# A change to a kernel

A Trainium2 kernel in raw Bass. Each change is traced through the code before it is run; then its result is given, and at the end why.

## The inputs

From the reference program:

~~~python
D_MODEL = 1024
BATCH = 1
SEQ = 256
DEPTH = 2
GRID_W = 64
CTX_LEN = 256
A_HEADS = 8
A_KV_HEADS = 2
A_HEAD_DIM = 64
ROPE_THETA = 10000.0
Q_BLOCK = 128
B_HEADS = 4
B_HEAD_DIM = 128
B_CHUNK = 128
B_CONV = 3
POOL_WINDOWS = (2, 4, 8, 16)
POOL_GROUP = D_MODEL // 4
N_EXPERTS = 16
EC_FACTOR = 2
D_EXPERT = 1024
NORM_EPS = 1e-6
A_Q = A_HEADS * A_HEAD_DIM
A_KV = A_KV_HEADS * A_HEAD_DIM
B_W = B_HEADS * B_HEAD_DIM
N_GATES = 2 * 2 * B_HEADS
EVEN_IN = A_Q + 2 * A_KV + 4 * B_W + N_GATES
MIX_W = A_Q + B_W
EVEN_SPLITS = (A_Q, A_Q + A_KV, A_Q + 2 * A_KV, A_Q + 2 * A_KV + B_W, A_Q + 2 * A_KV + 2 * B_W,
               A_Q + 2 * A_KV + 3 * B_W, A_Q + 2 * A_KV + 4 * B_W)
N_EVEN = (DEPTH + 1) // 2
N_ODD = DEPTH // 2
CHUNK = 64
D_FF = 2816
A_HEADS_2 = 4
A_QK_DIM = 64
A_V_DIM = 2 * A_QK_DIM
A_WIDTH = A_HEADS_2 * A_V_DIM
A_COLS = 3 * A_WIDTH
B_HEAD_DIM_2 = 64
B_WIDTH = D_MODEL - A_WIDTH
B_HEADS_2 = B_WIDTH // B_HEAD_DIM_2
B_DECAY_RANK = 64
B_A_RANK = 64
def setup_inputs(seed=0):
    out = dict(first_inputs(seed))
    for name, value in second_inputs(seed + 1).items():
        if name != "x":
            out[name + "_2"] = value
    return out
def setup_inputs(seed=0):
    import zlib
    import numpy as np
    out = dict(_drawn_inputs(seed))
    spreads = {}
    factors = {'g_norm1': 3.933,
     'g_qnorm': 8.0,
     'g_knorm': 8.0,
     'g_hnorm': 5.078,
     'rwkv_w_up_2': 8.0,
     'g_norm2': 4.744}
    for name, (base, spread) in spreads.items():
        noise = np.random.default_rng([zlib.crc32(name.encode()), seed]).standard_normal(out[name].shape)
        drawn = base * np.exp(spread * noise) if base else spread * noise
        out[name] = __import__('jax').numpy.asarray(drawn.astype(out[name].dtype))
    for name, factor in factors.items():
        out[name] = (out[name] * factor).astype(out[name].dtype)
    return out
~~~

## The kernel

This version passes the check below. Parts that the changes do not touch are left out, as marked.

~~~python
from contextlib import ExitStack
import numpy as np
import concourse.bass as bass
from concourse import mybir
F32 = mybir.dt.float32
F32R = mybir.dt.float32r
U32 = mybir.dt.uint32
ALU = mybir.AluOpType
ACT = mybir.ActivationFunctionType
AX = mybir.AxisListType.X
D = 1024
T = 256
EPS = 1e-6
SLOT = 4096
NEG = 1e30
# ... lines 16 to 20 left out
    at, n = {}, 0
    for name, k in (("cc", 16), ("g1", 16), ("g2", 16), ("bm", 96), ("nrm", 48), ("conv", 24), ("bgate", 1),
                    ("mu", 14), ("vec", 28)):
        at[name] = n
        n += k
    return at, n
def shape_constants():
# ... lines 28 to 43 left out
    rows = (np.arange(256) // 64).astype(f)
# ... lines 45 to 74 left out
    bias = np.where(allowed[None], -slopes[:, None, None] * np.abs(t[:, None] - t[None, :])[None], -NEG).astype(f)
# ... lines 76 to 93 left out
class Events:
    def __init__(self, nc, ctx):
        self.nc, self.ctx = nc, ctx
        self.sems, self.count, self.total, self.value = {}, {}, {}, {}
# ... lines 98 to 101 left out
    def up(self, name, *key, by=1):
        self.count[name] = self.count.get(name, 0) + by
        if key:
            assert not self.total or self.value[(name, *key)] == (name, self.count[name]), (name, key)
            self.value[(name, *key)] = (name, self.count[name])
        return self.sem(name), by
    def alias(self, name, *key):
        self.value[key] = (name, self.count[name])
    def at(self, *key):
        name, n = self.value.get(key, (None, 0))
        assert name or not self.total, key
        return (self.sem(name), n) if name else None
    def last(self, name):
        n = self.count.get(name, 0)
        return (self.sem(name), n) if n else None
    def end(self, *names):
        return [(self.sem(n), self.total[n]) for n in names if n in self.total]
# ... lines 119 to 123 left out
    def wait_ge(self, *events):
        need = {}
        for sem, n in (x for x in events if x is not None):
            if n > self.seen.get(sem.num, 0):
                need[sem.num] = (sem, max(n, need.get(sem.num, (sem, 0))[1]))
        for num, (sem, n) in need.items():
            self.e.wait_ge(sem, n)
            self.seen[num] = n
# ... lines 132 to 136 left out
class Psum:
    def __init__(self, ps):
        self.ps, self.bank = ps, {}
# ... lines 140 to 142 left out
    def take(self, ids, key, *freed):
        n = self.turn.get(ids, 0)
        self.turn[ids] = n + 1
        b = ids[n % len(ids)]
        self.bank[key] = b
        before = self.freed.get(b, ())
        self.freed[b] = freed
        return self.ps[:, b, :], before
    def of(self, *key):
        return self.ps[:, self.bank.get(key, 0), :]
class Ring:
    def __init__(self, tiles, E):
        self.tiles, self.E = tiles, E
# ... lines 156 to 158 left out
        self.turn, self.before = {}, {}
    def take(self, ids, name):
        n = self.turn.get(ids, 0)
        self.turn[ids] = n + 1
        i = ids[n % len(ids)]
        self.slot[name] = i
        before = self.before.get(i)
        self.before[i] = name
        return self.tiles[i], before, f"slot{i}"
    def of(self, name):
        return self.tiles[self.slot.get(name, 0)]
# ... lines 170 to 174 left out
    def at(self, name, at, shape, dt=F32):
        self.names[name] = self.names.get(name, 0) + 1
        if self.names[name] > 1:
            name = f"{name}{self.names[name]}"
        n = int(np.prod(shape))
        a = self.nc.alloc_sbuf_tensor_at(name, [128, n], dt, offset=self.base + 4 * at)[:, :]
        axes = "abcdef"[:len(shape)]
        if len(shape) > 1:
            a = a.rearrange(f"p ({' '.join(axes)}) -> p {' '.join(axes)}", **dict(zip(axes[:-1], shape[:-1])))
        return a
    def take(self, name, *shape, dt=F32):
        self.top = -(-self.top // 8) * 8
        a = self.at(name, self.top, shape, dt)
        self.top += int(np.prod(shape))
        assert self.top <= self.n, (name, self.top, self.n)
        return a
def mm(e, out, pairs, start=True, stop=True):
    n = len(pairs)
    for i, (l, r) in enumerate(pairs):
        ins = e.matmul(out, l, r, start=start and i == 0, stop=stop and i == n - 1, skip_group_check=True)
    return ins
# ... lines 196 to 212 left out
def every8(a, k):
    return a.rearrange("p (q k) -> p k q", k=8)[:, k, :]
def halves(a):
    return [a[:, 0, :], a[:, 1, :]]
def heads4(a):
    return a.rearrange("p (h d) -> p h d", h=4)
class Shared:
    def __init__(self, nc, ctx, I, out):
        self.nc, self.I, self.out = nc, I, out
        self.E = Events(nc, ctx)
        base = -(-nc.sbuf_base // 32) * 32
        ctx.enter_context(nc.sbuf_tensor("slab", [128, 53200 + 8], F32))
# ... lines 225 to 228 left out
        self.M = Memory(nc, base + 4 * 6 * SLOT, 53200 - 6 * SLOT)
        self.extra = self.M.n - 2 * SLOT
        self.R = Ring([ring[:, i, :] for i in range(6)] + [self.M.at(f"ring{i}", self.extra + i * SLOT, (SLOT,)) for i in range(2)], self.E)
        self.ps = ctx.enter_context(nc.psum_tensor("ps", [128, 8, 512], F32))
        self.B = Psum(self.ps)
        M = self.M
        self.X = M.take("X", 2, D)
# ... lines 236 to 238 left out
        M.top = -(-M.top // 8) * 8
        self.base_tile = k
        self.ident, self.iota = k[:, 0:128], k[:, 128:384]
        self.iota_p = [k[:, 384:385], k[:, 385:386]]
        self.eps, self.eps_ln, self.onecol = k[:, 386:387], k[:, 387:388], k[:, 388:389]
        self.bones, self.ones = k[:, 400:528], k[:, 656:784]
        self.keep = M.top
        self.router = [M.take(f"router{i}", 8, 16) for i in range(2)]
        self.gate = M.take("gate", 2, D)
        self.colm = [M.take(f"colm{i}", 48, 2) for i in range(2)]
        self.AC = [M.take(f"AC{i}", 2, 8, 2) for i in range(2)]
        self.at_pr = M.top
        self.PR = M.take("mod_rows", 2, 512)
# ... lines 252 to 257 stand in the diff
    def restart(self):
        self.E.restart()
# ... lines 260 to 268 left out
    def act_rms(self, a, w, sem, key, src, junk, st, n, *ready):
        E = self.E
        w.wait_ge(*ready)
        a.activation(junk, src, ACT.Square, accum_out=st[:, 0:1]).then_inc(*E.up(sem))
        w.wait_ge(E.last(sem))
        a.activation(st[:, 1:2], st[:, 0:1], ACT.Sqrt, scale=1.0 / n, bias=self.eps).then_inc(*E.up(sem, "root", *key))
    def dve_rms(self, v, w, sem, key, root, out, src, st, *ready):
        E = self.E
        w.wait_ge(root)
        v.reciprocal(st[:, 1:2], st[:, 1:2]).then_inc(*E.up(sem))
        w.wait_ge(E.last(sem), *ready)
        v.tensor_scalar(out, src, st[:, 1:2], None, ALU.mult).then_inc(*E.up(sem, "normed", *key))
    def pe_columns(self, e, w, sem, key, rows, nk, ids, evac, *ready, first=0, of=lambda a, k: a[:, k * 128:(k + 1) * 128]):
        E = self.E
        for kc in range(first, nk, 2):
            ps, free = self.B.take(ids, (sem, "col", *key, kc), (evac[kc // 2 % 2], "col", *key, kc))
            w.wait_ge(*(E.at(*f) for f in free), *ready)
            for u in range(2):
                for tt in range(2):
                    ins = e.transpose(ps[:, (2 * u + tt) * 128:(2 * u + tt + 1) * 128],
                                      of(rows[tt], kc + u), self.ident)
            ins.then_inc(*E.up(sem, "col", *key, kc))
    def dve_columns(self, v, w, sem, key, dst, pe, scale=None, shift=None, nk=8, off=0):
        E = self.E
        for kc in range(0, nk, 4):
            ps = self.B.of(pe, "col", *key, kc)
            w.wait_ge(E.at(pe, "col", *key, kc))
            if scale is None:
                v.tensor_copy(dst[:, kc:kc + 2, off:off + 256], ps.rearrange("p (a b) -> p a b", a=2)).then_inc(*E.up(sem, "col", *key, kc))
                continue
            for u in range(2):
                ins = v.tensor_scalar(dst[:, kc + u, off:off + 256], ps[:, u * 256:(u + 1) * 256], scale(kc + u), shift(kc + u),
                                      ALU.mult, ALU.add)
            ins.then_inc(*E.up(sem, "col", *key, kc))
    def act_columns(self, a, w, sem, key, dst, pe, scale=None, shift=None, nk=8, off=0):
        E = self.E
        for kc in range(2, nk, 4):
            ps = self.B.of(pe, "col", *key, kc)
            w.wait_ge(E.at(pe, "col", *key, kc))
            if scale is None:
                a.activation(dst[:, kc:kc + 2, off:off + 256], ps.rearrange("p (a b) -> p a b", a=2), ACT.Copy).then_inc(
                    *E.up(sem, "col", *key, kc))
                continue
            for u in range(2):
                ins = a.activation(dst[:, kc + u, off:off + 256], ps[:, u * 256:(u + 1) * 256], ACT.Identity,
                                   scale=scale(kc + u), bias=shift(kc + u))
            ins.then_inc(*E.up(sem, "col", *key, kc))
    def columns_done(self, dve, act, key, nk=8):
        return [self.E.at((dve, act)[kc // 2 % 2], "col", *key, kc) for kc in range(0, nk, 2)]
    def act_column_parts(self, a, w, sem, key, hi, pe, scale):
        E = self.E
# ... lines 320 to 326 left out
        E = self.E
# ... lines 328 to 336 left out
class Seam:
    Y_BANKS = (4, 6)
    def __init__(self, S):
        self.S = S
        M = S.M
# ... lines 342 to 347 left out
        self.st = M.take("seam_st", 2, 16)
        self.at_h = M.top
# ... lines 350 to 352 left out
        E = self.S.E
# ... lines 354 to 365 left out
        S, E, st = self.S, self.S.E, self.st[:, t, 8 * (what == "pre"):8 * (what == "pre") + 8]
# ... lines 367 to 375 left out
        S, E = self.S, self.S.E
# ... lines 377 to 379 left out
        S = self.S
        self.act_sums(a, w, "pre", n, t, 1.0 / D, S.eps, lambda hf: S.X[:, t, self.half(hf)], lambda hf: [self.S.E.at(*x(t, hf))])
    def act_high(self, a, w, n, t, at):
        S, E, B = self.S, self.S.E, self.S.B
        for k in range(8):
            ps = B.of("seam", n, t, k // 2)
            w.wait_ge(E.at("seam_pe", "col", n, t, k // 2))
            a.activation(self.HH[:, k, 128 * t:128 * t + 128], ps[:, 128 * (k % 2):128 * (k % 2) + 128], ACT.Copy,
                         scale=S.col("nrm", 1, 8 * at + k)).then_inc(*E.up("seam_act", "high", n, t, k))
    def x_of(self, n):
        return lambda t, hf: ("seam_dve", "x", n, t, hf)
# ... lines 391 to 405 left out
        E = self.S.E
# ... lines 407 to 411 left out
        S, E, st = self.S, self.S.E, self.st[:, t, 4:5]
# ... lines 413 to 419 left out
        S, E, st = self.S, self.S.E, self.st[:, t, 12:13]
# ... lines 421 to 425 left out
        S, E, B = self.S, self.S.E, self.S.B
# ... lines 427 to 444 left out
        S = self.S
# ... lines 446 to 451 left out
    def pe(self, e, w, n, t):
        S, E, B = self.S, self.S.E, self.S.B
        for pair in range(4):
            ps, free = B.take((0, 1, 2, 3), ("seam", n, t, pair), ("seam_dve", "low", n, t, 2 * pair + 1))
            w.wait_ge(*(E.at(*f) for f in free), E.at("seam_dve", "diagonal", n, t))
            for q in range(2):
                k = 2 * pair + q
                ins = e.matmul(ps[:, 128 * q:128 * q + 128], S.X[:, t, 128 * k:128 * k + 128], self.DG[:, t, :], start=True, stop=True,
                               skip_group_check=True)
            ins.then_inc(*E.up("seam_pe", "col", n, t, pair))
    def pe_rows(self, e, w, n, t, out, wh, wl):
        E, r = self.S.E, slice(128 * t, 128 * t + 128)
# ... lines 464 to 471 left out
class Parts:
    def __init__(self, S, buffers, loads):
        self.S, self.buffers = S, buffers
        self.names, self.n = [x[0] for x in loads], {x[0]: x[1] for x in loads}
        self.high, self.before, last = {}, {}, {}
        for at, (name, _, allowed) in enumerate(loads):
# ... lines 478 to 481 left out
        for at, name in enumerate(self.names):
# ... lines 483 to 488 left out
        S, n = self.S, self.n[name]
        return S.R.of(name)[:, 0:n], self.buffers[self.high[name]][:, 0:n], S.ring_r[:, S.R.slot.get(name, 0), 0:n]
    def of(self, name, k):
        _, hi, lo = self.views(name)
        return hi.rearrange("p (k n) -> p k n", k=k), lo.rearrange("p (k n) -> p k n", k=k)
    def ready(self, name):
        return self.S.E.at("split_dve", name, 1)
    def act(self, a, w, name):
        E = self.S.E
        s, hi, _ = self.views(name)
        n, before = self.n[name], self.before[name]
# ... lines 500 to 504 left out
        E = self.S.E
# ... lines 506 to 519 left out
def sp_columns(S, sp, w, ids, name, W, c0, n):
    s, before, sem = S.R.take(ids, name)
# ... lines 522 to 525 left out
def sp_neighbours(S, sp, w, ids, name, W, k0):
    s, before, sem = S.R.take(ids, name)
# ... lines 528 to 530 left out
def sp_rows(S, sp, w, ids, name, W, k0, nk):
    s, before, sem = S.R.take(ids, name)
# ... lines 533 to 538 left out
        self.S = S
    def sp(self, sp, w):
        S, E = self.S, self.S.E
# ... lines 542 to 544 left out
        S, E = self.S, self.S.E
# ... lines 546 to 552 left out
    def pool(self, g, w):
        S, E = self.S, self.S.E
        at = S.col_at["g2"]
        for i in range(2):
            for k in range(8):
                c = at + 8 * i + k
                g.dma_start(S.g2[16 * k:16 * k + 16, i, :], S.I["vc"][:, c:c + 1].rearrange("(a b) c -> a (b c)", b=8),
                            allow_slow_non_contiguous=True).then_inc(*E.up("second", by=16))
            g.dma_start(S.b2[:, i, :, :], S.I["b_mod"][i:i + 1, 3072:5120].rearrange("a (w p k) -> (a p) w k", w=2, k=8)).then_inc(*E.up("second", by=16))
    def dve(self, v, w):
        S, E = self.S, self.S.E
        w.wait_ge(*E.end("const"))
        v.memset(S.sc, 0.0).then_inc(*E.up("mod_dve", "zero"))
        v.tensor_reduce(S.pick, S.ident.rearrange("p (j c) -> p c j", j=4)[:, 0:2, :], AX, ALU.add).then_inc(*E.up("mod_dve", "pick"))
class Modulation:
    SECOND = (6, 7, 8, 9)
    def __init__(self, S):
        self.S = S
# ... lines 571 to 574 left out
        S, E = self.S, self.S.E
        i, blk = self.blocks[n]
        ps, free = S.B.take(ids, ("mod", n), ("mod_dve", "column", n))
# ... lines 578 to 586 left out
        S, E = self.S, self.S.E
        blk = self.blocks[n][1]
        ps, row = S.B.of("mod", n), S.PR[:, n % 2, :]
# ... lines 590 to 598 left out
        S, E = self.S, self.S.E
        i, blk = self.blocks[n]
        ps = S.B.of("mod", n)
# ... lines 602 to 611 left out
        E = self.S.E
# ... lines 613 to 617 left out
        S, E = self.S, self.S.E
# ... lines 619 to 623 left out
        S, E = self.S, self.S.E
# ... lines 625 to 629 left out
    def pe_gate(self, e, w, i, which, ids, *ready, by=None):
        S, E = self.S, self.S.E
        for hf in range(2):
            ps, free = S.B.take(ids, ("gate", i, which, hf), by[hf] if by else ((f"mod_act", f"mod_dve")[hf], "gate", i, which))
            w.wait_ge(*(E.at(*f) for f in free), *ready)
            for q in range(4):
                t = 24 * which + 16 + 4 * hf + q
                ins = e.matmul(ps[:, 128 * q:128 * q + 128], S.colm[i][:, t, 0:1].broadcast_to([128, 128]), S.ident, start=True, stop=True,
                               skip_group_check=True)
            ins.then_inc(*E.up("mod_pe", "gate", i, which, hf))
    def act_gate(self, a, w, i, which):
        S, E = self.S, self.S.E
        w.wait_ge(E.at("mod_pe", "gate", i, which, 0))
        a.activation(S.gate[:, which, 0:512], S.B.of("gate", i, which, 0), ACT.Copy).then_inc(*E.up("mod_act", "gate", i, which))
    def dve_gate(self, v, w, i, which):
        S, E = self.S, self.S.E
        w.wait_ge(E.at("mod_pe", "gate", i, which, 1))
        v.tensor_copy(S.gate[:, which, 512:1024], S.B.of("gate", i, which, 1)).then_inc(*E.up("mod_dve", "gate", i, which))
# ... lines 648 to 658 left out
    def pe_rest(self, e, w):
        E = self.S.E
        rest = self.rest()
        for at in range(len(rest) + 1):
# ... lines 663 to 667 left out
                w.wait_ge(E.at("mod_act", "row", n))
                self.pe_sums(e, n)
            yield
# ... lines 671 to 676 stand in the diff
            if at:
                self.dve_column(v, w, rest[at - 1][0])
            yield
        for which in range(2):
            self.dve_gate(v, w, 0, which)
            yield
# ... lines 683 to 689 stand in the diff
        for n, _ in self.rest():
            w.wait_ge(E.at("mod_pe", "product", n), E.at("mod_pe", "turned", n - 2))
            a.activation(S.PR[:, n % 2, :], S.B.of("mod", n), ACT.Copy).then_inc(*E.up("mod_act", "row", n))
# ... lines 693 to 700 left out
class Even:
    SLOTS = (0, 1, 2)
    def __init__(self, S, mod):
        self.S, self.mod = S, mod
        M = S.M
        self.top = M.top
        self.stat = M.take("ev_stat", 96)
# ... lines 708 to 721 left out
        M.top = -(-M.top // 8) * 8
# ... lines 723 to 725 left out
        self.HT = self.QK
        at2 = M.top
        self.XN, self.CTX = M.take("ev_XN", 2, D), M.take("CTX", 2, D)
        self.junk = self.QK[:, 0:4, :].rearrange("p (a b) c -> p a (b c)", a=2)
        M.top = at2
        self.RAW = M.take("RAW", 8, 512)
        M.top = at2
# ... lines 733 to 748 left out
        M.top = self.top
# ... lines 750 to 754 left out
        at = names.index(("in", c0)) + 1
        return names[at] if at < len(names) else None
    def sp(self, sp, w):
        S, E = self.S, self.S.E
# ... lines 759 to 766 left out
    def pe(self, e, w):
        S, E, B = self.S, self.S.E, self.S.B
        six = (0, 1, 2, 3, 4, 5)
        ev = ("even_dve", "even_act")
        normed = {x: [E.at("even_dve", "normed", x, t) for t in range(2)] for x in ("lat", "ctx")}
# ... lines 772 to 780 left out
        ps, free = B.take(six, ("gates",), ("even_dve", "gates"))
# ... lines 782 to 820 left out
        S, E, B = self.S, self.S.E, self.S.B
        for (c0, n), tiles, by, what in self.row_forms():
# ... lines 823 to 833 left out
    def pe_gates(self, e, w):
        S, E, B = self.S, self.S.E, self.S.B
# ... lines 836 to 843 left out
        R = slice(0, 36)
        for n, (src, by) in enumerate(((self.BB, "even_dve"), (self.G16, "even_act"))):
# ... lines 846 to 851 left out
        ps, free = B.take(four, ("ends",), ("even_dve", "ends"))
# ... lines 853 to 863 left out
        S, E, B = self.S, self.S.E, self.S.B
# ... lines 865 to 884 left out
        S, E, B = self.S, self.S.E, self.S.B
# ... lines 886 to 916 left out
    def rows(self):
        return self.MT[:, 4:8, :].rearrange("p (a b) c -> p a (b c)", a=2)
    def turned(self):
        E = self.S.E
# ... lines 921 to 926 left out
        E = self.S.E
        return [E.at("even_dve", "gatecol", 0), E.at("even_act", "gatecol", 1), E.at("even_act", "kr", 2), E.at("even_dve", "kr", 3),
                E.at("even_act", "v", 3), E.at("even_pool", "one"), E.at("even_dve", "ends"), E.at("even_act", "ws"), E.at("even_pe", "o", 3)]
    def pe_lanes(self, e, w):
        S, E, B = self.S, self.S.E, self.S.B
        R = slice(0, 36)
# ... lines 933 to 963 left out
        S, E, B = self.S, self.S.E, self.S.B
        ps, free = B.take((2,), ("hm", h), ("lane_act", "hmt", h))
# ... lines 966 to 970 left out
        S, E, B = self.S, self.S.E, self.S.B
# ... lines 972 to 981 left out
        A, C = S.scale_of(0, 0), S.shift_of(0, 0)
# ... lines 983 to 993 left out
        for first, lo, nxt in ((4, 0, 2), (0, 256, 3)):
# ... lines 995 to 1000 left out
                v.tensor_scalar(d, s, w1, None, ALU.mult).then_inc(*E.up("even_dve"))
                w.wait_ge(E.last("even_dve"))
                v.scalar_tensor_tensor(d[:, :, 1:256], s[:, :, 0:255], w0, d[:, :, 1:256], ALU.mult, ALU.add).then_inc(*E.up("even_dve"))
                w.wait_ge(E.last("even_dve"))
                v.scalar_tensor_tensor(d[:, :, 0:255], s[:, :, 1:256], w2, d[:, :, 0:255], ALU.mult, ALU.add).then_inc(*E.up("even_dve", "conv", j))
# ... lines 1006 to 1016 left out
                v.tensor_tensor(S.X[:, t, sl], S.X[:, t, sl], self.tmp[:, half, :], ALU.add).then_inc(*E.up("even_dve", "x", half, t))
    def dve_rows(self, v, w):
        S, E, B = self.S, self.S.E, self.S.B
        for n, ((c0, cols), tiles, by, what) in enumerate(self.row_forms()):
# ... lines 1021 to 1028 left out
                    v.tensor_copy(self.VA[:, t, :], ps[:, 128:256]).then_inc(*E.up("even_dve", "kv", t))
                yield
    def dve_gates(self, v, w):
        S, E, B = self.S, self.S.E, self.S.B
# ... lines 1033 to 1039 left out
            v.tensor_copy(straight(dst[32:36, :]), flip(ps[32:36, :])).then_inc(*E.up("even_dve", "pick", n))
        yield
        R = slice(0, 36)
        w.wait_ge(E.last("even_dve"))
        v.scalar_tensor_tensor(BB[R, :], LF[R, :], -1.0, LF[R, :], ALU.mult, ALU.max).then_inc(*E.up("even_dve", "absf"))
        w.wait_ge(E.at("even_act", "lnf"))
        v.scalar_tensor_tensor(LF[R, :], LF[R, :], 0.0, BB[R, :], ALU.min, ALU.subtract).then_inc(*E.up("even_dve"))
# ... lines 1047 to 1049 left out
        v.tensor_tensor_scan(BB[R, :], one, LF[R, :], 0.0, ALU.mult, ALU.add).then_inc(*E.up("even_dve"))
        w.wait_ge(E.last("even_dve"))
        v.tensor_tensor(IG[R, :], IG[R, :], BB[R, :], ALU.subtract).then_inc(*E.up("even_dve"))
# ... lines 1053 to 1220 left out
    def act(self, a, w):
# ... lines 1222 to 1227 left out
        A, C = S.scale_of(0, 0), S.shift_of(0, 0)
# ... lines 1229 to 1269 left out
    def act_gates(self, a, w):
        S, E, B = self.S, self.S.E, self.S.B
        R = slice(0, 36)
# ... lines 1273 to 1375 left out
    def pool_loads(self, g):
# ... lines 1377 to 1384 left out
        for i in range(2):
            g.dma_start(S.router[i], S.I["w_router"][i].rearrange("(p k) e -> p k e", k=8)).then_inc(*E.up("routers", by=16))
    def pool(self, g, w):
        S, E = self.S, self.S.E
        for j in range(4, 8):
            w.wait_ge(E.at("even_act", "qk", j))
            g.tensor_scalar(self.QK[:, j, :], self.QK[:, j, :], 128.0 ** -0.5, None, ALU.mult).then_inc(*E.up("even_pool", "k", j))
        g.memset(self.V1[:, :, :, 128:129], 1.0).then_inc(*E.up("even_pool", "one"))
        w.wait_ge(E.at("even_dve", "conv", 3))
        g.memset(self.IG, 0.0)
        g.memset(self.LF, 0.0).then_inc(*E.up("even_pool", "zero"))
        rope = self.rope[:, 0, :, :].unsqueeze(2)
        w.wait_ge(E.at("att_dve", "normed", 0))
        g.tensor_tensor(self.T1[:, 0:256].rearrange("p (t h d) -> p t h d", t=2, h=2), self.KA[:, 2:4, :, 0, :], rope.broadcast_to([128, 2, 2, 64]),
                        ALU.mult).then_inc(*E.up("att_pool", "cos", 0))
        w.wait_ge(E.at("att_dve", "normed", 1))
        g.tensor_tensor(self.T1.rearrange("p (t h d) -> p t h d", t=2, h=8), self.QA.rearrange("p t (h d) -> p t h d", h=8),
                        rope.broadcast_to([128, 2, 8, 64]), ALU.mult).then_inc(*E.up("att_pool", "cos", 1))
MOE = ("moe_pe", "moe_dve", "moe_act", "moe_pool")
class Moe:
    SLOTS = (0, 3, 4, 5, 1, 2, 6, 7)
    def __init__(self, S, mod):
# ... lines 1407 to 1409 left out
        self.XS = M.take("XS", 8, 512)
        at_x = M.top
        self.XN = M.take("moe_XN", 2, D)
# ... lines 1413 to 1429 stand in the diff
        self.GU = [ps[:, 0, 0:256], ps[:, 1, 0:256]]
        self.O = [ps[:, 2, :], ps[:, 3, :]]
# ... lines 1432 to 1435 left out
    def halves_of(self, n):
        for which, name in enumerate(("w_exp_gate", "w_exp_up")):
            for hk in range(2):
                yield which, name, hk
    def sp(self, sp, w, i):
        S, E = self.S, self.S.E
        for n in range(16):
            for which, name, hk in self.halves_of(n):
                if i == 0 and n == 0 and which == 0 and hk == 1:
                    w.wait_ge(E.at("lane_pe", "num", 7), E.at("att_pe", "o", 7))
                if i == 0 and n == 1 and which == 0 and hk == 0:
                    w.wait_ge(E.at("even_dve", "x", 1, 1))
# ... lines 1448 to 1487 stand in the diff
                W = S.R.of(load).rearrange("p (k n) -> p k n", k=4)
                w.wait_ge(S.R.loaded(load), E.at("moe_dve", "act", i, n - 1) if n else None)
                for k in range(4):
                    for j in range(4):
                        ins = e.matmul(self.GU[which][32 * j:32 * j + 32, :], self.XS[:, 4 * hk + k, 32 * n:32 * n + 32],
                                       W[:, k, 256 * j:256 * j + 256], start=hk == 0 and k == 0, stop=hk == 1 and k == 3, skip_group_check=True)
                ins.then_inc(*E.up("moe_pe", "gu", i, n, which, hk))
# ... lines 1495 to 1497 left out
            for hk in range(2):
# ... lines 1499 to 1501 left out
                for hf in range(2):
                    for j in range(4):
                        kk = 4 * hk + j
                        ins = e.matmul(self.O[hf][32 * j:32 * j + 32, :], self.AT[:, kk, :], W[:, j, 512 * hf:512 * hf + 512],
                                       start=hk == 0, stop=hk == 1, skip_group_check=True)
                ins.then_inc(*E.up("moe_pe", "down", i, n, hk))
                E.alias("moe_pe", "used", load)
# ... lines 1509 to 1514 stand in the diff
        for t in range(2):
            for hf in range(2):
                ins = e.matmul(self.Y[:, 2 * t + hf, :], self.GR[:, n, t * 128:(t + 1) * 128], self.OS[:, hf * 512:(hf + 1) * 512],
                               start=n == 0, stop=n == 15, skip_group_check=True)
        ins.then_inc(*E.up("moe_pe", "comb", i, n))
    def dve(self, v, w, i):
        S, E, B = self.S, self.S.E, self.S.B
# ... lines 1522 to 1538 stand in the diff
        v.tensor_tensor(self.AF, self.AF, stat[:, 14:16].unsqueeze(2).broadcast_to([128, 2, 16]), ALU.mult).then_inc(*E.up("moe_dve", "softmax", i))
        r = slice(0, 16)
# ... lines 1541 to 1572 stand in the diff
        for n in range(16):
            w.wait_ge(E.at("moe_act", "silu", i, n), E.at("moe_pe", "gu", i, n, 1, 1))
            v.tensor_tensor(self.AA, self.SG, self.GU[1], ALU.mult).then_inc(*E.up("moe_dve", "act", i, n))
            w.wait_ge(E.at("moe_dve", "act", i, n), E.at("moe_pe", "down", i, n - 1, 1) if n else None)
            v.transpose(self.AT, self.AA.rearrange("p (c k) -> p k c", k=8)).then_inc(*E.up("moe_dve", "at", i, n))
            w.wait_ge(E.at("moe_pe", "down", i, n, 1), E.at("moe_pe", "comb", i, n - 1) if n else None)
            for hf in range(2):
                sl = slice(512 * hf, 512 * hf + 512)
                ins = v.tensor_tensor(self.OS[:, sl], self.O[hf], S.gate[:, 1, sl], ALU.mult)
            ins.then_inc(*E.up("moe_dve", "os", i, n))
        w.wait_ge(E.at("moe_pe", "comb", i, 15))
        for t in range(2):
            for hf in range(2):
# ... lines 1586 to 1591 stand in the diff
            *self.S.E.up("moe_dve", "rep", what, i))
    def act(self, a, w, i):
        S, E, B = self.S, self.S.E, self.S.B
# ... lines 1595 to 1624 stand in the diff
        self.S, self.mod, self.moe = S, mod, moe
        M = S.M
        M.top = S.after_first
        self.XN = M.take("mix_XN", 2, D)
        self.HT = M.take("mix_HT", 8, 256)
        self.U = M.take("U", 2, D)
# ... lines 1631 to 1635 left out
    def pe(self, e, w):
# ... lines 1637 to 1641 left out
        for half in range(2):
            W = S.R.of(("odd", half)).rearrange("p (k n) -> p k n", k=8)
            for t in range(2):
                ps, free = B.take(ids, ("u", half, t), (("mix_act", "mix_dve")[t], "u", half, t))
                w.wait_ge(*(E.at(*f) for f in free), S.R.loaded(("odd", half)), *S.columns_done("mix_dve", "mix_act", ("h",)))
                mm(e, ps, [(self.HT[:, k, t * 128:(t + 1) * 128], W[:, k, :]) for k in range(8)]).then_inc(*E.up("mix_pe", "u", half, t))
            E.alias("mix_pe", "used", ("odd", half))
        for c in range(0, 8, 2):
            ps, free = B.take(ids, ("mean", c), (("mix_act", "mix_dve")[c // 2 % 2], "mean", c))
            w.wait_ge(*(E.at(*f) for f in free), *E.end("pool_const"), E.at("mix_act", "u", 1, 0), E.at("mix_dve", "u", 1, 1))
# ... lines 1652 to 1662 left out
    def dve(self, v, w):
# ... lines 1664 to 1667 left out
        A, C = S.scale_of(1, 0), S.shift_of(1, 0)
# ... lines 1669 to 1690 left out
    def act(self, a, w):
# ... lines 1692 to 1697 left out
        A, C = S.scale_of(1, 0), S.shift_of(1, 0)
# ... lines 1699 to 1739 left out
class Ffn:
# ... lines 1741 to 1752 left out
    def sp(self, sp, w, s, ids):
# ... lines 1754 to 1756 left out
        for blk in range(11):
            slot, before, sem = S.R.take(ids, ("gu", s, blk))
# ... lines 1759 to 1766 left out
    def pool(self, g, w, s, n):
        S, E = self.S, self.S.E
        i, j = self.where(s)
        self.seam.load_row(g, w, n, i, 1 + 4 * j)
        for f in range(2, 22):
            w.wait_ge(E.at("ffn_act", "ah", s, f))
            g.tensor_tensor(self.AL[:, f, :], self.SG[:, f % 4, :], self.AH[:, f, :].bitcast(F32), ALU.subtract).then_inc(*E.up("ffn_pool", "low", s, f))
# ... lines 1774 to 1866 left out
class Rwkv:
# ... lines 1868 to 2030 left out
    def pe_rwkv(self, e, w):
        S, E, B = self.S, self.S.E, self.S.B
        four = (0, 1, 2, 3)
        D_, A_ = "rwk_dve", "rwk_act"
# ... lines 2035 to 2149 left out
    def pe_chunks(self, e, w):
        E, B = self.S.E, self.S.B
        D_, A_ = "rwk_dve", "rwk_act"
# ... lines 2153 to 2754 left out
    def pool(self, g, w):
        S, E = self.S, self.S.E
        self.seam.load_row(g, w, 5, 1, 3)
        w.wait_ge(E.at("ffn_pe", "y", 2, 1, 1))
        g.dma_start(self.DC, S.I["k_decay"].rearrange("p (a b c) -> p a b c", a=4, b=2)).then_inc(*E.up("ret_const", by=16))
# ... lines 2760 to 2796 left out
class Kernel:
# ... lines 2798 to 2891 left out
    def gpsimd(self, g):
        S, E, w = self.S, self.S.E, Waits(g)
# ... lines 2894 to 2899 stand in the diff
        self.ffn.pool(g, w, 1, 3)
        self.ffn.pool(g, w, 2, 4)
# ... lines 2902 to 2957 left out
~~~

## The check

Each version is built for the chip and then run in the instruction-level simulator with its race detector on. The run must end, and the outputs must be finite and agree with the reference within bounds. A version can fail by a data race, a semaphore race, a deadlock, NaN or inf, wrong values, a read of memory that it has not written, or a refusal by the build. The simulator fills memory that was never written with NaN and refuses most reads of bytes that still belong to an earlier tile.

## Change 1, to the kernel above

~~~diff
--- before.py
+++ after.py
@@ -252,6 +252,7 @@
         self.at_sc = M.top
         self.sc = M.take("sc", 8, 32)
         self.pick = M.take("pick", 8)[:, 0:2]
+        self.rconst = M.take("rconst", 2, 16)
         self.root = M.take("root", 8)
         self.g2, self.b2 = M.take("g2", 2, 8), M.take("b2", 2, 2, 8)
         self.after_first = M.top
@@ -671,6 +672,13 @@
         for which in range(2):
             self.pe_gate(e, w, 0, which, (1, 7), E.at("mod_dve", "column", 6 * which + 5))
             yield
+        S = self.S
+        ps, free = S.B.take((1, 7), ("rconst",), ("mod_dve", "rconst"))
+        w.wait_ge(*(E.at(*f) for f in free), *E.end("routers"), E.at("mod_dve", "column", 23))
+        for i in range(2):
+            ins = mm(e, ps[:, 16 * i:16 * i + 16], [(S.colm[i][:, 24 + k, 0:1].broadcast_to([128, 128]), S.router[i][:, k, :]) for k in range(8)])
+        ins.then_inc(*E.up("mod_pe", "rconst"))
+        yield
     def dve_rest(self, v, w):
         rest = self.rest()
         for at in range(len(rest) + 1):
@@ -683,7 +691,12 @@
         self.dve_scale(v, w, 0, 1)
         for which in range(2):
             self.dve_scale(v, w, 1, which)
-        self.S.E.alias("mod_dve", "mod_rest")
+        S, E = self.S, self.S.E
+        w.wait_ge(E.at("mod_pe", "rconst"), E.last("mod_dve"))
+        v.tensor_copy(S.rconst.rearrange("p a b -> p (a b)"), S.B.of("rconst")[:, 0:32]).then_inc(*E.up("mod_dve", "rconst"))
+        for i in range(2):
+            v.tensor_tensor(S.router[i], S.router[i], S.AC[i][:, 1, :, 0:1].broadcast_to([128, 8, 16]), ALU.mult).then_inc(*E.up("mod_dve", "router", i))
+        E.alias("mod_dve", "mod_rest")
         yield
     def act_rest(self, a, w):
         S, E = self.S, self.S.E
@@ -1413,17 +1426,17 @@
         at_h = M.top
         self.HT = M.take("moe_HT", 8, 256)
         self.GR = M.at("GR", at_x, (16, 256))
-        self.CUR, self.MI, self.REP = (M.at(n, at_h + 512 * i, s) for i, (n, s) in enumerate((("CUR", (2, 256)), ("MI", (16, 32)), ("REP", (128,)))))
+        self.CUR, self.MI, self.REP = M.at("CUR", at_h, (4, 256)), M.at("MI", at_h + 1024, (2, 16, 16)), M.at("REP", at_h + 1536, (128,))
         at_b = M.top
         self.XH, self.XL = M.take("XH", 2, D, dt=F32R), M.take("XL", 2, D, dt=F32R)
         self.at_small = M.top
-        self.AF = M.take("AF", 2, 16)
+        self.AF, self.LG = M.take("AF", 2, 16), M.take("LG", 2, 16)
         self.stat = M.take("moe_stat", 24)
         self.VL, self.IX, self.IF = (M.take(n, 32) for n in ("VL", "IX", "IF"))
         self.IC, self.VCOL = M.take("IC", 16), M.take("VCOL", 16)
         self.SG, self.AA = M.take("SG", 256), M.take("AA", 256)
         assert M.top <= S.extra
-        self.PN = M.at("PN", S.at_pr, (2, 512), F32R)
+        self.PN = M.at("PN", S.at_pr, (2, 2, 256), F32R)
         self.OS, self.AT = M.at("OS", S.at_pr, (D,)), M.at("AT", S.at_sc, (8, 32))
         self.junk = [self.XS[:, 2 * t:2 * t + 2, :].rearrange("p a b -> p (a b)") for t in range(2)]
         ps = S.ps
@@ -1448,40 +1461,45 @@
                 sp_neighbours(S, sp, w, self.SLOTS, (name, i, n, hk), S.I[name][i, n], 4 * hk)
             for hk in range(2):
                 sp_neighbours(S, sp, w, self.SLOTS, ("w_exp_down", i, n, hk), S.I["w_exp_down"][i, n], 4 * hk)
-    def x_before(self, i, t):
-        return self.S.E.at(*(("mix_dve", "x", t, 1) if i else ("even_dve", "x", 1, t)))
     def before(self, i):
         return [*self.S.E.end(*EVEN, *LANES, *ATT), self.S.E.at("mod_rest"), self.S.E.at("mod_act", "gate", 0, 1)] if i == 0 else self.S.E.end(*MIX)
     def pe(self, e, w, i):
         S, E, B = self.S, self.S.E, self.S.B
-        six = (0, 1, 2, 3, 4, 5)
         r = slice(0, 16)
-        S.pe_columns(e, w, "moe_pe", ("h", i), halves(self.XN), 8, six, ("moe_dve", "moe_act"),
-                     *(E.at("moe_dve", "normed", "h", i, t) for t in range(2)), of=every8)
-        lg, free = B.take(six, ("logits", i), ("moe_act", "exp", i))
-        w.wait_ge(*(E.at(*f) for f in free), *E.end("routers"), *S.columns_done("moe_dve", "moe_act", ("h", i)))
-        for t in range(2):
+        for t in range(2):
+            w.wait_ge(*(E.at(*x) for x in self.x_of(i, t)))
+            for u in range(2):
+                ps, free = B.take(((2, 4), (5, 6))[t], ("xt", i, t, u), (("moe_act", "moe_dve")[t], "xt", i, t, u))
+                w.wait_ge(*(E.at(*f) for f in free))
+                for q in range(4):
+                    ins = e.transpose(ps[:, 128 * q:128 * q + 128], every8(S.X[:, t, :], 4 * u + q), S.ident)
+                ins.then_inc(*E.up("moe_pe", "xt", i, t, u))
+        lg, free = B.take((7,), ("logits", i), ("moe_dve", "logits", i))
+        w.wait_ge(*(E.at(*f) for f in free), E.at("mod_dve", "router", i))
+        for t in range(2):
+            w.wait_ge(*(E.at(("moe_act", "moe_dve")[t], "xt", i, t, u) for u in range(2)))
             ins = mm(e, lg[:, 16 * t:16 * t + 16], [(self.HT[:, k, t * 128:(t + 1) * 128], S.router[i][:, k, :]) for k in range(8)])
         ins.then_inc(*E.up("moe_pe", "logits", i))
-        ps, free = B.take(six, ("aff", i), ("moe_dve", "aff", i))
+        ps, free = B.take((6,), ("aff", i), ("moe_dve", "aff", i))
         w.wait_ge(*(E.at(*f) for f in free), E.at("moe_dve", "softmax", i))
         for t in range(2):
             ins = e.transpose(ps[0:16, t * 128:(t + 1) * 128], self.AF[:, t, :], S.ident)
         ins.then_inc(*E.up("moe_pe", "aff", i))
-        ps, free = B.take(six, ("tokens", i), ("moe_dve", "pick", i))
-        w.wait_ge(*(E.at(*f) for f in free), E.at("moe_dve", "diagonal", i))
-        e.matmul(ps, S.ones[r, :], self.MI[r, :, :].rearrange("p a b -> p (a b)"), start=True, stop=True, skip_group_check=True).then_inc(
-            *E.up("moe_pe", "tokens", i))
-        for k in range(8):
-            if k < 2:
-                what = ("index", "value")[k]
-                ps, free = B.take(six, (what, i), ("moe_dve", what, i))
-                w.wait_ge(*(E.at(*f) for f in free), E.at("moe_dve", "rep", what, i))
-                e.transpose(ps[:, 0:16], self.REP[r, :], S.ident[r, 0:16]).then_inc(*E.up("moe_pe", what, i))
-            ps, free = B.take(six, ("xs", i, k), (("moe_act", "moe_dve")[k % 2], "xs", i, k))
-            w.wait_ge(*(E.at(*f) for f in free), E.at("moe_dve", "pick", i), E.at("moe_dve", "xl", i, 1))
-            mm(e, ps, [(every8(x[:, t, :], k), self.PN[:, t, :]) for t in range(2) for x in (self.XH, self.XL)]).then_inc(*E.up("moe_pe", "xs", i, k))
-        w.wait_ge(*(E.at(("moe_act", "moe_dve")[k % 2], "xs", i, k) for k in range(8)))
+        for c in range(2):
+            ps, free = B.take((4, 5), ("tokens", i, c), ("moe_dve", "pick", i, c))
+            w.wait_ge(*(E.at(*f) for f in free), E.at("moe_dve", "diagonal", i, c))
+            e.matmul(ps[:, 0:256], S.ones[r, :], self.MI[r, c, :, :].rearrange("p a b -> p (a b)"), start=True, stop=True, skip_group_check=True).then_inc(
+                *E.up("moe_pe", "tokens", i, c))
+            for k in range(8):
+                ps, free = B.take((0, 1, 2, 3), ("xs", i, c, k), (self.by(c, k), "xs", i, c, k))
+                w.wait_ge(*(E.at(*f) for f in free), E.at("moe_dve", "pick", i, c), E.at("moe_pool", "xl", i, 1))
+                mm(e, ps[:, 0:256], [(every8(x[:, t, :], k), self.PN[:, t, c, :]) for t in range(2) for x in (self.XH, self.XL)]).then_inc(
+                    *E.up("moe_pe", "xs", i, c, k))
+        for what in ("index", "value"):
+            ps, free = B.take((6, 7), (what, i), ("moe_dve", what, i))
+            w.wait_ge(*(E.at(*f) for f in free), E.at("moe_dve", "rep", what, i))
+            e.transpose(ps[:, 0:16], self.REP[r, :], S.ident[r, 0:16]).then_inc(*E.up("moe_pe", what, i))
+        w.wait_ge(*(E.at(self.by(c, k), "xs", i, c, k) for c in range(2) for k in range(8)))
         for n in range(16):
             for which, name, hk in self.halves_of(n):
                 load = (name, i, n, hk)
@@ -1509,6 +1527,12 @@
         self.pe_combine(e, w, i, 15)
         for b in range(8):
             B.freed[b] = (("moe_dve", "act", i, 15) if b < 2 else ("moe_dve", "os", i, 15) if b < 4 else ("moe_dve", "x", i, 1),)
+    def x_of(self, i, t):
+        return [("mix_dve", "x", t, 1) if i else ("even_dve", "x", 1, t)]
+    def by(self, c, k):
+        return "moe_dve" if c and k % 2 else "moe_act"
+    def rows(self, i, c, k):
+        return self.XS[:, k, :].rearrange("p (e c j) -> p c e j", c=2, j=16)[:, c, :, :]
     def pe_combine(self, e, w, i, n):
         E = self.S.E
         w.wait_ge(E.at("moe_dve", "os", i, n), E.at("moe_dve", "gr", i))
@@ -1522,17 +1546,20 @@
         w.wait_ge(*self.before(i))
         A, C = S.scale_of(i, 1), S.shift_of(i, 1)
         stat = self.stat
-        for t in range(2):
-            S.dve_rms(v, w, "moe_dve", ("h", i, t), E.at("moe_act", "root", "h", i, t), self.XN[:, t, :], S.X[:, t, :], S.root[:, 2 * t:2 * t + 2])
-        S.dve_columns(v, w, "moe_dve", ("h", i), self.HT, "moe_pe", lambda k: A(k, 0), lambda k: C(k, 0))
-        for t in range(2):
-            w.wait_ge(E.at("moe_act", "xh", i, t))
-            v.tensor_tensor(self.XL[:, t, :], self.XN[:, t, :], self.XH[:, t, :].bitcast(F32), ALU.subtract).then_inc(*E.up("moe_dve", "xl", i, t))
-        lg = B.of("logits", i)
-        w.wait_ge(E.at("moe_pe", "logits", i))
-        v.tensor_reduce(stat[:, 8:10], lg[:, 0:32].rearrange("p (t e) -> p t e", t=2), AX, ALU.max).then_inc(*E.up("moe_dve"))
+        for u in range(2):
+            w.wait_ge(E.at("moe_pe", "xt", i, 1, u))
+            v.tensor_copy(self.HT[:, 4 * u:4 * u + 4, 128:256], heads4(B.of("xt", i, 1, u))).then_inc(*E.up("moe_dve", "xt", i, 1, u))
+        for t in range(2):
+            st = S.root[:, 2 * t + 1:2 * t + 2]
+            w.wait_ge(E.at("moe_act", "root", "h", i, t))
+            v.reciprocal(st, st).then_inc(*E.up("moe_dve", "norm", i, t))
+        w.wait_ge(E.at("moe_pe", "logits", i), E.last("moe_dve"))
+        for t in range(2):
+            ins = v.scalar_tensor_tensor(self.LG[:, t, :], B.of("logits", i)[:, 16 * t:16 * t + 16], S.root[:, 2 * t + 1:2 * t + 2], S.rconst[:, i, :],
+                                         ALU.mult, ALU.add)
+        ins.then_inc(*E.up("moe_dve", "logits", i))
         w.wait_ge(E.last("moe_dve"))
-        v.tensor_scalar(stat[:, 10:12], stat[:, 8:10], -1.0, None, ALU.mult).then_inc(*E.up("moe_dve", "max", i))
+        v.tensor_reduce(stat[:, 10:12], self.LG, AX, ALU.max, negate=True).then_inc(*E.up("moe_dve", "max", i))
         w.wait_ge(E.at("moe_act", "exp", i))
         v.reciprocal(stat[:, 14:16], stat[:, 12:14]).then_inc(*E.up("moe_dve"))
         w.wait_ge(E.last("moe_dve"))
@@ -1541,32 +1568,23 @@
         w.wait_ge(E.at("moe_pe", "aff", i))
         v.tensor_copy(self.CUR[r, 0, :], B.of("aff", i)[r, 0:256]).then_inc(*E.up("moe_dve", "aff", i))
         for q in range(4):
-            cur, nxt = self.CUR[r, q % 2, :], self.CUR[r, (q + 1) % 2, :]
-            v8, i8 = self.VL[r, 8 * q:8 * q + 8], self.IX[r, 8 * q:8 * q + 8].bitcast(U32)
-            w.wait_ge(E.last("moe_dve"))
-            v.max(v8, cur).then_inc(*E.up("moe_dve"))
-            w.wait_ge(E.last("moe_dve"))
-            v.max_index(i8, v8, cur)
-            v.match_replace(nxt, v8, cur, -1.0).then_inc(*E.up("moe_dve"))
-        w.wait_ge(E.last("moe_dve"))
-        v.tensor_copy(self.IF[r, :], self.IX[r, :].bitcast(U32)).then_inc(*E.up("moe_dve"))
-        w.wait_ge(E.last("moe_dve"))
-        v.tensor_tensor(self.MI[r, :, :], self.IF[r, :].unsqueeze(1).broadcast_to([16, 16, 32]),
-                        S.ident[r, 0:16].unsqueeze(2).broadcast_to([16, 16, 32]), ALU.mult).then_inc(*E.up("moe_dve", "diagonal", i))
+            self.dve_largest(v, w, i, q)
+            if q % 2:
+                self.dve_tokens(v, w, i, q // 2)
+            if q == 2:
+                self.dve_pick(v, w, i, 0)
         self.dve_repeat(v, w, i, "index", self.IF)
-        w.wait_ge(E.at("moe_pe", "tokens", i))
-        for t in range(2):
-            ins = v.tensor_scalar(self.PN[:, t, :], B.of("tokens", i), S.iota_p[t], None, ALU.is_equal)
-        ins.then_inc(*E.up("moe_dve", "pick", i))
+        self.dve_pick(v, w, i, 1)
         w.wait_ge(E.at("moe_pe", "index", i))
         v.tensor_copy(self.IC, B.of("index", i)[:, 0:16]).then_inc(*E.up("moe_dve", "index", i))
         self.dve_repeat(v, w, i, "value", self.VL)
+        for k in range(1, 8, 2):
+            w.wait_ge(E.at("moe_pe", "xs", i, 1, k))
+            v.tensor_scalar(self.rows(i, 1, k), B.of("xs", i, 1, k)[:, 0:256].rearrange("p (e j) -> p e j", j=16), A(k, 0), C(k, 0), ALU.mult, ALU.add).then_inc(
+                *E.up("moe_dve", "xs", i, 1, k))
         w.wait_ge(E.at("moe_pe", "value", i))
         v.tensor_copy(self.VCOL, B.of("value", i)[:, 0:16]).then_inc(*E.up("moe_dve", "value", i))
-        for k in range(1, 8, 2):
-            w.wait_ge(E.at("moe_pe", "xs", i, k))
-            v.tensor_scalar(self.XS[:, k, :], B.of("xs", i, k), A(k, 0), C(k, 0), ALU.mult, ALU.add).then_inc(*E.up("moe_dve", "xs", i, k))
-        w.wait_ge(E.at("moe_dve", "value", i))
+        w.wait_ge(E.at("moe_dve", "value", i), E.at("moe_pool", "xl", i, 1))
         for n in range(16):
             ins = v.tensor_scalar(self.GR[:, n, :], S.iota, self.IC[:, n:n + 1], self.VCOL[:, n:n + 1], ALU.is_equal, ALU.mult)
         ins.then_inc(*E.up("moe_dve", "gr", i))
@@ -1586,6 +1604,32 @@
                 sl = slice(512 * hf, 512 * hf + 512)
                 ins = v.tensor_tensor(S.X[:, t, sl], S.X[:, t, sl], self.Y[:, 2 * t + hf, :], ALU.add)
             ins.then_inc(*E.up("moe_dve", "x", i, t))
+    def dve_largest(self, v, w, i, q):
+        E, r = self.S.E, slice(0, 16)
+        cur, v8 = self.CUR[r, q, :], self.VL[r, 8 * q:8 * q + 8]
+        w.wait_ge(E.last("moe_dve"))
+        v.max(v8, cur).then_inc(*E.up("moe_dve", "max8", i, q))
+        if q < 3:
+            w.wait_ge(E.last("moe_dve"))
+            v.match_replace(self.CUR[r, q + 1, :], v8, cur, -1.0).then_inc(*E.up("moe_dve"))
+    def dve_tokens(self, v, w, i, c):
+        S, E, r = self.S, self.S.E, slice(0, 16)
+        for q in (2 * c, 2 * c + 1):
+            w.wait_ge(E.at("moe_dve", "max8", i, q))
+            ins = v.max_index(self.IX[r, 8 * q:8 * q + 8].bitcast(U32), self.VL[r, 8 * q:8 * q + 8], self.CUR[r, q, :])
+        ins.then_inc(*E.up("moe_dve"))
+        h = slice(16 * c, 16 * c + 16)
+        w.wait_ge(E.last("moe_dve"))
+        v.tensor_copy(self.IF[r, h], self.IX[r, h].bitcast(U32)).then_inc(*E.up("moe_dve"))
+        w.wait_ge(E.last("moe_dve"))
+        v.tensor_tensor(self.MI[r, c, :, :], self.IF[r, h].unsqueeze(1).broadcast_to([16, 16, 16]),
+                        S.ident[r, 0:16].unsqueeze(2).broadcast_to([16, 16, 16]), ALU.mult).then_inc(*E.up("moe_dve", "diagonal", i, c))
+    def dve_pick(self, v, w, i, c):
+        S, E, B = self.S, self.S.E, self.S.B
+        w.wait_ge(E.at("moe_pe", "tokens", i, c))
+        for t in range(2):
+            ins = v.tensor_scalar(self.PN[:, t, c, :], B.of("tokens", i, c)[:, 0:256], S.iota_p[t], None, ALU.is_equal)
+        ins.then_inc(*E.up("moe_dve", "pick", i, c))
     def dve_repeat(self, v, w, i, what, src):
         r = slice(0, 16)
         v.tensor_copy(self.REP[r, :].rearrange("p (a b) -> p a b", a=4), src[r, :].unsqueeze(1).broadcast_to([16, 4, 32])).then_inc(
@@ -1595,30 +1639,44 @@
         A, C = S.scale_of(i, 1), S.shift_of(i, 1)
         stat = self.stat
         for t in range(2):
-            S.act_rms(a, w, "moe_act", ("h", i, t), S.X[:, t, :], self.junk[t], S.root[:, 2 * t:2 * t + 2], D, self.x_before(i, t))
-        w.wait_ge(*self.before(i))
-        S.act_columns(a, w, "moe_act", ("h", i), self.HT, "moe_pe", lambda k: A(k, 0), lambda k: C(k, 0))
-        for t in range(2):
-            w.wait_ge(E.at("moe_dve", "normed", "h", i, t))
+            S.act_rms(a, w, "moe_act", ("h", i, t), S.X[:, t, :], self.junk[t], S.root[:, 2 * t:2 * t + 2], D, *(E.at(*x) for x in self.x_of(i, t)))
+            if t == 0:
+                w.wait_ge(*self.before(i))
+                for u in range(2):
+                    w.wait_ge(E.at("moe_pe", "xt", i, 0, u))
+                    a.activation(self.HT[:, 4 * u:4 * u + 4, 0:128], heads4(B.of("xt", i, 0, u)), ACT.Copy).then_inc(*E.up("moe_act", "xt", i, 0, u))
+        for t in range(2):
+            w.wait_ge(E.at("moe_dve", "norm", i, t))
+            a.activation(self.XN[:, t, :], S.X[:, t, :], ACT.Copy, scale=S.root[:, 2 * t + 1:2 * t + 2]).then_inc(*E.up("moe_act", "xn", i, t))
+        for t in range(2):
+            if t:
+                w.wait_ge(E.at("moe_dve", "max", i))
+                for u in range(2):
+                    ins = a.activation(self.AF[:, u, :], self.LG[:, u, :], ACT.Exp, bias=stat[:, 10 + u:11 + u], accum_out=stat[:, 12 + u:13 + u])
+                ins.then_inc(*E.up("moe_act", "exp", i))
+            w.wait_ge(E.at("moe_act", "xn", i, t))
             a.activation(self.XH[:, t, :], self.XN[:, t, :], ACT.Copy).then_inc(*E.up("moe_act", "xh", i, t))
-        w.wait_ge(E.at("moe_dve", "max", i))
-        for t in range(2):
-            ins = a.activation(self.AF[:, t, :], B.of("logits", i)[:, 16 * t:16 * t + 16], ACT.Exp, bias=stat[:, 10 + t:11 + t],
-                               accum_out=stat[:, 12 + t:13 + t])
-        ins.then_inc(*E.up("moe_act", "exp", i))
-        for k in range(0, 8, 2):
-            w.wait_ge(E.at("moe_pe", "xs", i, k))
-            a.activation(self.XS[:, k, :], B.of("xs", i, k), ACT.Identity, scale=A(k, 0), bias=C(k, 0)).then_inc(*E.up("moe_act", "xs", i, k))
+        for c in range(2):
+            for k in range(8):
+                if self.by(c, k) == "moe_act":
+                    w.wait_ge(E.at("moe_pe", "xs", i, c, k))
+                    a.activation(self.rows(i, c, k), B.of("xs", i, c, k)[:, 0:256].rearrange("p (e j) -> p e j", j=16), ACT.Identity, scale=A(k, 0),
+                                 bias=C(k, 0)).then_inc(*E.up("moe_act", "xs", i, c, k))
         if i == 0:
-            w.wait_ge(E.at("moe_dve", "gr", 0), E.at("moe_pe", "xs", 0, 7))
+            w.wait_ge(E.at("moe_dve", "gr", 0), E.at("moe_pe", "xs", 0, 1, 7))
             I = S.I
             a.dma_start(self.BD, I["k_band"].rearrange("p (a b c) -> p a b c", a=4, b=2)).then_inc(*E.up("pool_const", by=16))
             a.dma_start(self.WG, I["w_pool_grp"][0].rearrange("g (k p) n -> p g k n", p=128)).then_inc(*E.up("pool_const", by=16))
             a.dma_start(self.SPG, I["s_pool"][0:1, :].broadcast_to([128, D])).then_inc(*E.up("pool_const", by=16))
-        w.wait_ge(E.at("moe_dve", "gr", i), E.at("moe_pe", "xs", i, 7))
+        w.wait_ge(E.at("moe_dve", "gr", i), E.at("moe_pe", "xs", i, 1, 7))
         for n in range(16):
             w.wait_ge(E.at("moe_pe", "gu", i, n, 0, 1), E.at("moe_dve", "act", i, n - 1) if n else None)
             a.activation(self.SG, self.GU[0], ACT.Silu).then_inc(*E.up("moe_act", "silu", i, n))
+    def pool(self, g, w, i):
+        E = self.S.E
+        for t in range(2):
+            w.wait_ge(E.at("moe_act", "xh", i, t))
+            g.tensor_tensor(self.XL[:, t, :], self.XN[:, t, :], self.XH[:, t, :].bitcast(F32), ALU.subtract).then_inc(*E.up("moe_pool", "xl", i, t))
 MIX = ("mix_pe", "mix_dve", "mix_act")
 class PoolMixer:
     def __init__(self, S, mod, moe):
@@ -2894,6 +2952,8 @@
         self.start.pool(g, w)
         self.even.pool_loads(g)
         self.even.pool(g, w)
+        for i in range(2):
+            self.moe.pool(g, w, i)
         w.wait_ge(*E.end("fin_dve"))
         self.ffn.pool(g, w, 0, 1)
         self.rwkv.pool(g, w)
~~~

### Trace

1. Hunks in order.
   - `Shared` takes `rconst` (2×16) between `pick` and `root`.
   - `pe_rest` adds matmuls of shift column times router into a bank of (1, 7). `dve_rest` copies them to `rconst`, scales `S.router[i]` in place, then aliases `mod_rest`.
   - `Moe.__init__`: `CUR` becomes (4,256), `MI` (2,16,16), `PN` (2,2,256), and `LG` is new.
   - `Moe.pe`: raw X is transposed into banks (2,4) and (5,6). Logits go to 7, aff to 6, tokens per half `c` to (4,5), xs per half to (0,1,2,3), index and value to (6,7), after the `c` loop.
   - Helpers `x_of`, `by`, `rows`.
   - `Moe.dve`: HT copies, reciprocals, `LG`, top-8 split into `dve_largest`/`dve_tokens`/`dve_pick`, with the xs evacuation moved.
   - `Moe.act`: HT copy, `XN`, exp from `LG`, xs evacuation per half. New `Moe.pool` computes `XL`, and `gpsimd` calls it for both layers.

2. `rconst`: does anything read it early? PE waits `*E.end("routers"), E.at("mod_dve", "column", 23)` and multiplies a [128,128] broadcast column by [128,16], eight terms into 16 columns per layer. DVE waits `E.at("mod_pe", "rconst")` before copying and before overwriting `S.router`, so PE's router read is finished. The logits reader comes after `E.at("mod_rest")` in `before(0)`, an alias taken after `("router", 1)`. Ordered. Whether columns 24..31 hold the shift is decided in left-out lines.

3. The generators: `pe_rest` gains a step after the two gate steps, and `dve_rest` has its last step at that same position. No circle shows here; the interleaving itself is left out.

4. Aliased tiles. `CUR` covers at_h+0..1023, `MI` +1024..1535, `REP` +1536..1663, all inside `HT`'s 2048 words. The first write to them is `v.tensor_copy(self.CUR[r, 0, :], ...)` after `moe_pe aff`, which PE issues after the logits that read HT; aff also depends on softmax, hence on exp, max and the logits event. `GR` covers XN too, and is written after `E.at("moe_pool", "xl", i, 1)`, whose pool instructions waited for both `xh`. Both readers of XN are therefore done. `PN` is 1024 words, the size of `PR`.

5. Operands. `scalar_tensor_tensor` into `LG` has one PSUM tensor input; its pointer scalar and `rconst` are SBUF, and all start at partition 0. The Trainium skill allows VectorE one tensor input from PSUM, so this is legal. `Moe.pool` touches only SBUF, so GpSimd's lack of a PSUM port is respected. `negate=True` on the reduce is a builder argument that nothing printed contradicts.

6. Front section, layer 0. PE writes xt (0,0) in bank 2, (0,1) in 4, (1,0) in 5, (1,1) in 6. ACT copies the t=0 pair and DVE the t=1 pair. Neither waits for anything later than those transposes apart from `before`. ACT then does the t=1 root, DVE takes both reciprocals, and PE's logits wait for all four copies. DVE makes `LG` and max; ACT does XN, xh 0, exp, xh 1; DVE does softmax; PE does aff in bank 6, freed by `("moe_dve","xt",0,1,1)`. This advances.

7. First half, c=0. DVE runs q=0, q=1, `dve_tokens(…, 0)`, giving diagonal 0. PE writes tokens 0. DVE runs q=2, then `dve_pick(…, 0)`. PE's xs (0,k) use four banks; from k=4 each waits for the event of the entry four turns before. `by(0, k)` is `"moe_act"` for every k, and ACT's loop takes c=0 in order k=0..7, having only xh and exp ahead of it. `xl 1` comes from pool. All eight xs of c=0 finish.

8. Second half, c=1. Does every evacuator get there? DVE runs q=3 and `dve_tokens(…, 1)`, giving diagonal 1, then `dve_repeat(…, "index", …)`, then `dve_pick(…, 1)`, which waits for PE's tokens 1. PE issues tokens 1 after xs (0,7). Pick 1 completes, and PE proceeds to xs (1,k).
   - Counting turns within this layer, (c,k) takes turn 8c+k from its start. (1,0) is 8, (1,1) is 9, (1,2) is 10, (1,3) is 11; their previous occupants are (0,4)..(0,7), all freed by ACT. These four issue.
   - (1,4) is turn 12. Its occupant is (1,0), freed by `("moe_act","xs",0,1,0)`; ACT reaches that after c=0. It issues.
   - (1,5) is turn 13. Its occupant is (1,1), and `by(1, 1)` is `"moe_dve"`, so `w.wait_ge(*(E.at(*f) for f in free), ...)` waits for `("moe_dve","xs",0,1,1)`.
   An earlier offset of the (0,1,2,3) turn counter would shift all banks equally; turns 13 and 9 stay four apart.

9. Where does DVE produce `("moe_dve","xs",0,1,1)`? After `self.dve_pick(v, w, i, 1)` the next DVE line is `w.wait_ge(E.at("moe_pe", "index", i))`, then the `IC` copy, `dve_repeat(…, "value", …)`, and only then `for k in range(1, 8, 2):` with the xs evacuations. So DVE must see PE's index event first.
   On PE, `for what in ("index", "value"):` stands at the indentation of `for c in range(2):`, so the index transpose is issued after xs (1,7), and thus after xs (1,5).
   PE is stopped before xs (1,5) for DVE's xs (1,1). DVE is stopped before xs (1,1) for PE's index. This is a closed circle.

10. Could either wait already be satisfied? `moe_dve` counts rise in DVE program order: pick 1, index, rep value, xs (1,1). PE has seen at most pick 1, so the xs (1,1) value is higher and the wait is emitted. `moe_pe` index likewise lies above every xs count, and PE has incremented only through xs (1,4). No other engine increments these names in the printed lines. ACT needs xs (1,2), which exists, then (1,4), then (1,6), where it stops too. TensorE's queue offers no escape: the Trainium skill says it pulls only weight loads ahead, with matmuls staying in program order, and the blocked semaphore wait is on that stream.

11. Remaining places. Index and value take banks 6 and 7, freed by aff and logits, and the expert loop's banks are reached after all xs waits. `E.at("moe_pe", "xs", 0, 1, 7)` in ACT's tail matches the new keys. Nothing here comes earlier than the circle.

12. Weighing: the circle in steps 8 to 10 depends on no timing; it closes in layer 0 on every schedule, before any output exists. The left-out column meaning and memory total could add faults, but nothing printed shows one. The forecast is a deadlock between TensorE, at the sixth xs matmul group of the second half, and VectorE, at its wait for the index transpose.

Verdict before the run: it deadlocks (chance of passing: 3 in 100).

### Result

The version deadlocked.

~~~text
DeadlockException: Deadlock detected!
simulate(): machine quiescent with 43 timeline(s) still parked — deadlock:
  core 0 I-14699: parked on SemWait { wait: SyncWait { sync_type: semaphore, id: 114, ant_name: Some("moe_pe"), wait_mode: sem_ge_imm, wait_value: Some(25), wait_reg: None }, receive_overhead_ns: 7 }
  core 0 I-16857: parked on SemWait { wait: SyncWait { sync_type: semaphore, id: 114, ant_name: Some("moe_pe"), wait_mode: sem_ge_imm, wait_value: Some(23), wait_reg: None }, receive_overhead_ns: 8 }
  core 0 I-18503: parked on SemWait { wait: SyncWait { sync_type: semaphore, id: 145, ant_name: Some("moe_act"), wait_mode: sem_ge_imm, wait_value: Some(48), wait_reg: None }, receive_overhead_ns: 35 }
[cut]
~~~

## Trying a fix

Step 9 found this circle. By count, `moe_pe` 25 is VectorE's index wait, and 23 is ScalarE's wait for xs (1,6); `moe_act` 48 is GpSimd's layer-1 `xh` wait. TensorE's line is cut. Repair: issue index before the second xs half.

~~~diff
--- before.py
+++ after.py
@@ -1491,4 +1491,8 @@
             e.matmul(ps[:, 0:256], S.ones[r, :], self.MI[r, c, :, :].rearrange("p a b -> p (a b)"), start=True, stop=True, skip_group_check=True).then_inc(
                 *E.up("moe_pe", "tokens", i, c))
+            if c:
+                ps, free = B.take((6, 7), ("index", i), ("moe_dve", "index", i))
+                w.wait_ge(*(E.at(*f) for f in free), E.at("moe_dve", "rep", "index", i))
+                e.transpose(ps[:, 0:16], self.REP[r, :], S.ident[r, 0:16]).then_inc(*E.up("moe_pe", "index", i))
             for k in range(8):
                 ps, free = B.take((0, 1, 2, 3), ("xs", i, c, k), (self.by(c, k), "xs", i, c, k))
@@ -1496,8 +1500,7 @@
                 mm(e, ps[:, 0:256], [(every8(x[:, t, :], k), self.PN[:, t, c, :]) for t in range(2) for x in (self.XH, self.XL)]).then_inc(
                     *E.up("moe_pe", "xs", i, c, k))
-        for what in ("index", "value"):
-            ps, free = B.take((6, 7), (what, i), ("moe_dve", what, i))
-            w.wait_ge(*(E.at(*f) for f in free), E.at("moe_dve", "rep", what, i))
-            e.transpose(ps[:, 0:16], self.REP[r, :], S.ident[r, 0:16]).then_inc(*E.up("moe_pe", what, i))
+        ps, free = B.take((6, 7), ("value", i), ("moe_dve", "value", i))
+        w.wait_ge(*(E.at(*f) for f in free), E.at("moe_dve", "rep", "value", i))
+        e.transpose(ps[:, 0:16], self.REP[r, :], S.ident[r, 0:16]).then_inc(*E.up("moe_pe", "value", i))
         w.wait_ge(*(E.at(self.by(c, k), "xs", i, c, k) for c in range(2) for k in range(8)))
         for n in range(16):
~~~

VectorE makes the repeated index after diagonal 1 without waiting for TensorE, so the moved transpose can run. VectorE then passes its index wait, prepares the value and evacuates xs (1,1), which frees the bank for xs (1,5). Index and value keep banks 6 and 7, and `REP` is rewritten only after index. The main risk is a fault in left-out layout or later code that the deadlock hid; a pass is likelier. Chance of passing: 85 in 100.

The patched version passed the check.

The run confirms that the patched version completes with agreeing outputs; it was not run on a chip. The patch cures the fault. It gives up only the place of the index transpose behind the second half's xs groups. The repeated index already precedes pick 1 on VectorE, so xs gains no later VectorE event to wait for. The code also allows mending VectorE's order instead, by putting its xs loop before the index wait.

## Why change 1 failed

The deciding rule is that a circle of waits which nothing can break never advances; it follows from the code's program order on both engines. In the starting kernel the transposes were issued at `k < 2`, before any bank needed a late DVE evacuation. A chip would hang too (not run): the Trainium skill lists unsatisfiable semaphore waits as a cause of hangs.

The trace in hindsight. The forecast of a deadlock was right. Steps 8 to 10 decided it, and step 10's account of ACT stopping at (1,6) agrees with the printed 23.

One slip, without effect: step 7 says "having only xh and exp ahead of it", but the two `xn` activations, the `xt` copies and the `act_rms` calls also stand ahead in ACT's stream.

Steps 2 and 3 left the shift columns and generator interleaving to left-out lines. The patched version passes in the simulator with those hunks unchanged, which settles both doubts there.

To carry over. When a producer's instruction moves behind a loop over rotating PSUM banks, check that the engine freeing those banks does not wait for that instruction before an evacuation that the loop itself needs in order to finish.
